# A change to a kernel

A Trainium2 kernel in Tile. Each change is traced through the code before it is run; then its result is given, and at the end why.

## The inputs

From the reference program:

~~~python
D_MODEL = 1024
BATCH = 1
SEQ = 256
DEPTH = 2
CTX_LEN = 256
GRID_W = 64
MLA_HEADS = 8
MLA_NOPE = 64
MLA_ROPE = 32
MLA_V = 64
MLA_QK = MLA_NOPE + MLA_ROPE
Q_LORA = 768
KV_LORA = 256
NA_HEADS = 8
NA_DIM = 64
NA_KH = 8
NA_KW = 16
D_FF = 4 * D_MODEL
N_BRANCH = 2
ROPE_BASE = 10000.0
ROPE_PAIRS = MLA_ROPE // 4
EPS = 1e-6
Q_BLOCK = 128
OFF_CQ = N_BRANCH * D_MODEL
OFF_CKV = OFF_CQ + Q_LORA
OFF_KR = OFF_CKV + KV_LORA
OFF_NA = OFF_KR + MLA_ROPE
IN_COLS = OFF_NA + 3 * NA_HEADS * NA_DIM
kernel_name = "hybrid_mla_natten_dit_trunk"
_drawn_inputs = setup_inputs
def setup_inputs(seed: int = 0) -> dict:
    key = jax.random.key(seed)
    ks = jax.random.split(key, 24)
    L = DEPTH
    gain = lambda k, n: 1.0 + _normal(k, (L, n), 0.1)
    return {
        "x": _normal(ks[0], (BATCH, SEQ, D_MODEL), 1.0),
        "c": _normal(ks[1], (BATCH, D_MODEL), 1.0),
        "ctx": _normal(ks[2], (BATCH, CTX_LEN, D_MODEL), 1.0),
        "c_ctx": _normal(ks[3], (D_MODEL,), 1.0),
        "w_ada": _normal(ks[4], (L, D_MODEL, 6 * D_MODEL), D_MODEL ** -0.5),
        "b_ada": _normal(ks[5], (L, 6 * D_MODEL), 0.02),
        "g_attn": gain(ks[6], D_MODEL),
        "w_in": _normal(ks[7], (L, D_MODEL, IN_COLS), D_MODEL ** -0.5),
        "g_qa": gain(ks[8], Q_LORA),
        "w_uq": _normal(ks[9], (L, Q_LORA, MLA_HEADS * MLA_QK), Q_LORA ** -0.5),
        "g_kva": gain(ks[10], KV_LORA),
        "w_ukv": _normal(ks[11], (L, KV_LORA, MLA_HEADS * (MLA_NOPE + MLA_V)), KV_LORA ** -0.5),
        "g_mla_q": gain(ks[12], MLA_QK),
        "g_mla_k": gain(ks[13], MLA_QK),
        "g_na_q": gain(ks[14], NA_DIM),
        "g_na_k": gain(ks[15], NA_DIM),
        "rpb": _normal(ks[16], (L, NA_HEADS, 2 * NA_KH - 1, 2 * NA_KW - 1), 0.1),
        "w_mla_o": _normal(ks[17], (L, MLA_HEADS * MLA_V, D_MODEL), (MLA_HEADS * MLA_V) ** -0.5),
        "w_na_o": _normal(ks[18], (L, NA_HEADS * NA_DIM, D_MODEL), (NA_HEADS * NA_DIM) ** -0.5),
        "w_out": _normal(ks[19], (L, D_MODEL, D_MODEL), D_MODEL ** -0.5),
        "g_mlp": gain(ks[20], D_MODEL),
        "w_ff1": _normal(ks[21], (L, D_MODEL, D_FF), D_MODEL ** -0.5),
        "w_ff2": _normal(ks[22], (L, D_FF, D_MODEL), D_FF ** -0.5),
    }
def setup_inputs(seed=0):
    import zlib
    import numpy as np
    out = dict(_drawn_inputs(seed))
    spreads = {}
    factors = {'g_attn': 3.37,
     'g_qa': 8.0,
     'g_kva': 3.461,
     'g_mla_q': 8.0,
     'g_mla_k': 8.0,
     'g_na_q': 8.0,
     'g_na_k': 8.0,
     'rpb': 8.0}
    for name, (base, spread) in spreads.items():
        noise = np.random.default_rng([zlib.crc32(name.encode()), seed]).standard_normal(out[name].shape)
        drawn = base * np.exp(spread * noise) if base else spread * noise
        out[name] = __import__('jax').numpy.asarray(drawn.astype(out[name].dtype))
    for name, factor in factors.items():
        out[name] = (out[name] * factor).astype(out[name].dtype)
    return out
~~~

## The kernel

This version passes the check below.

~~~python
from contextlib import ExitStack
import concourse.bass as bass
import concourse.tile as tile
from concourse import mybir
from concourse._compat import with_exitstack
F32 = mybir.dt.float32
F32R = mybir.dt.float32r
AF = mybir.ActivationFunctionType
ALU = mybir.AluOpType
AX = mybir.AxisListType.X
D = 1024
KD = 8
DEPTH = 2
LC = 256
LX = 256
TT = LC + LX
GW = 64
ROWS = LX // GW
NH = 8
NOPE = 64
RD = 32
HD = 64
QK = NOPE + RD
QL = 768
KVL = 256
DFF = 4096
OFF_CQ = 2 * D
OFF_CKV = OFF_CQ + QL
OFF_KR = OFF_CKV + KVL
OFF_NA = OFF_KR + RD
RW = 31
RPB = 15 * RW
EPS = 1e-6
NRAW, NHL, NTMP = 5, 3, 5
NG0 = 6
NSP = (3, 3, 3)
QSC = float(QK) ** -0.5
NSC = float(HD) ** -0.5
@with_exitstack
def trunk(ctx: ExitStack, tc, t):
    nc = tc.nc
    PSUM = bass.MemoryType.PSUM
    const = ctx.enter_context(tc.tile_pool(name="const", bufs=1))
    wp = ctx.enter_context(tc.tile_pool(name="w", bufs=1))
    act = ctx.enter_context(tc.tile_pool(name="act", bufs=1))
    sp = ctx.enter_context(tc.tile_pool(name="sp", bufs=1))
    pp = ctx.enter_context(tc.tile_pool(name="pp", bufs=1, space=PSUM))
    BANKS = {"A": 3, "B": 2, "C": 2, "D": 1}
    def ps(tag):
        return pp.tile([128, 512], F32, tag="ps" + tag, name="ps" + tag, bufs=BANKS[tag])
    cyc = [0]
    def psx():
        cyc[0] += 1
        return ps("ABACBAC"[cyc[0] % 7])
    ident = const.tile([128, 128], F32, name="ident")
    nc.sync.dma_start(out=ident, in_=t["ident"])
    rev = const.tile([128, 128], F32, name="rev")
    wmask = const.tile([128, GW], F32, name="wmask")
    ropec = const.tile([128, 2, 2, RD], F32, name="ropec")
    ropeq = const.tile([128, DEPTH, 2, 2, RD], F32, name="ropeq")
    gqr = const.tile([128, DEPTH, RD], F32, name="gqr")
    gkr = const.tile([128, DEPTH, RD], F32, name="gkr")
    gcm = const.tile([QK, DEPTH], F32, name="gcm")
    gcn = const.tile([128, DEPTH], F32, name="gcn")
    def bc(ap2d):
        return bass.AP(tensor=ap2d.tensor, offset=ap2d.offset, ap=[[0, 128]] + list(ap2d.ap))
    ones = const.tile([128, 3], F32, name="ones")
    nc.vector.memset(ones[:, 0:1], 1.0 / D)
    nc.vector.memset(ones[:, 1:2], 1.0 / QL)
    nc.vector.memset(ones[:, 2:3], 1.0 / KVL)
    mhalf = const.tile([128, 1], F32, name="mhalf")
    nc.vector.memset(mhalf, -0.5)
    NPR = 48 + 8 + 8 + 6 + 2
    prow = [const.tile([NPR, 128], F32, name=f"prow{l}") for l in range(DEPTH)]
    crow = const.tile([16, 128], F32, name="crow")
    pT = const.tile([128, DEPTH, NPR], F32, name="pT")
    cT = const.tile([128, 16], F32, name="cT")
    xT_d = tc.dram_tile([128, KD, TT], F32, name="xT_d")
    g_d = tc.dram_tile([128, 16, TT], F32, name="g_d")
    def mm3(out, sh, sl, mh, ml, first, last):
        nc.tensor.matmul(out, sh, mh, start=first, stop=False)
        nc.tensor.matmul(out, sh, ml, start=False, stop=False)
        nc.tensor.matmul(out, sl, mh, start=False, stop=last)
    def raw_tile():
        return wp.tile([128, 1024], F32, tag="raw", name="raw", bufs=NRAW)
    def hl_tile():
        hi = wp.tile([128, 1024], F32R, tag="whi", name="whi", bufs=NHL)
        lo = wp.tile([128, 1024], F32R, tag="wlo", name="wlo", bufs=NHL)
        return hi, lo
    def v3(tl, k, n):
        return tl[:, : k * n].rearrange("p (k n) -> p k n", k=k)
    def wraw(w, k0, kc, c0, cols, alt=None):
        raw = v3(alt() if alt else raw_tile(), kc, cols)
        nc.sync.dma_start(
            out=raw,
            in_=w[k0 * 128:(k0 + kc) * 128, c0:c0 + cols].rearrange("(k p) f -> p k f", p=128),
        )
        return raw
    def wsplit(src, k, n):
        hi, lo = hl_tile()
        hi, lo = v3(hi, k, n), v3(lo, k, n)
        nc.scalar.activation(out=hi, in_=src, func=AF.Copy)
        nc.vector.tensor_tensor(out=lo, in0=src, in1=hi.bitcast(F32), op=ALU.subtract)
        return hi, lo
    def proj_a(w, k0, kc, f0, nf, moves, cols, evac, bank=None):
        mh, ml = moves
        N = cols.stop - cols.start
        per = 8 // kc
        for f in range(0, nf, per):
            raw = wraw(w, k0, kc, (f0 + f) * 128, per * 128)
            h, lo = wsplit(raw, kc, per * 128)
            for j in range(per):
                fs = slice(j * 128, (j + 1) * 128)
                o = (ps(bank[(f + j) % len(bank)]) if bank else psx())[:, :N]
                for k in range(kc):
                    mm3(o, h[:, k, fs], lo[:, k, fs], mh(k)[:, cols], ml(k)[:, cols], k == 0, k == kc - 1)
                evac(f + j, o)
                flush()
                if tick[0]:
                    ntick[0] += 1
                    if ntick[0] % tick[0] == 0 and len(fill) > keep[0]:
                        filler(1, "BC"[ntick[0] // tick[0] % 2])
    tick, ntick, keep = [0], [0], [0]
    def rsqrt(dst, src):
        n = 1
        for d in src.shape[1:]:
            n *= d
        e = mhalf[:, 0:1].to_broadcast([128, n])
        return nc.gpsimd.tensor_tensor(out=dst, in0=src, in1=e, op=ALU.pow)
    silu = const.tile([128, KD, 32], F32, name="silu")
    modT = [const.tile([128, 48, 2], F32, name=f"modT{l}") for l in range(DEPTH)]
    A1 = [const.tile([128, KD, 2], F32, name=f"A1_{l}") for l in range(DEPTH)]
    A2 = [const.tile([128, KD, 2], F32, name=f"A2_{l}") for l in range(DEPTH)]
    G1 = [const.tile([128, KD, 2], F32, name=f"G1_{l}") for l in range(DEPTH)]
    def ada_unit(l, j, f, bank="C", alt=None, defer=False):
        c0 = j * 8 + f
        o = ps(bank)
        for r in range(2):
            raw = wraw(t["w_ada"][l], r * 4, 4, c0 * 128, 256, alt)
            for g in range(4):
                k = r * 4 + g
                nc.tensor.matmul(
                    o[32 * g:32 * g + 32, :256], silu[:, k], raw[:, g],
                    start=(r == 0), stop=(r == 1),
                    tile_position=(0, 32 * g),
                )
        s = sp.tile([128, 256], F32, tag="ada", name="ada", bufs=2)
        nc.scalar.activation(out=s, in_=o[:, :256], func=AF.Copy)
        def second():
            o2 = ps(bank)
            for b in range(2):
                nc.tensor.transpose(o2[:, b * 128:(b + 1) * 128], s[:, b * 128:(b + 1) * 128], ident)
            m = modT[l][:, c0:c0 + 2, :]
            nc.vector.tensor_reduce(
                out=m, in_=o2[:, :256].rearrange("p (b g z) -> p b z g", b=2, g=4)[:, :, 0:2, :],
                op=ALU.add, axis=AX,
            )
            nc.vector.tensor_tensor(
                out=m, in0=m, in1=pT[:, l, c0:c0 + 2].unsqueeze(2).to_broadcast([128, 2, 2]), op=ALU.add)
            if j in (1, 4):
                go = 48 if j == 1 else 56
                A = (A1 if j == 1 else A2)[l]
                nc.vector.scalar_tensor_tensor(
                    out=A[:, f:f + 2, :], in0=m, scalar=1.0,
                    in1=pT[:, l, go + f:go + f + 2].unsqueeze(2).to_broadcast([128, 2, 2]),
                    op0=ALU.add, op1=ALU.mult)
            if j == 2:
                nc.vector.tensor_scalar(out=G1[l][:, f:f + 2, :], in0=m, scalar1=0.5, scalar2=None, op0=ALU.mult)
        if not defer:
            return second()
        ada_late.append(second)
    ada_late = []
    def r_tok(acc, T, col):
        nt = T // 128
        o = ps("D")
        for i in range(nt):
            nc.tensor.matmul(o[:, i:i + 1], acc[:, i * 128:(i + 1) * 128], ones[:, col:col + 1],
                             start=True, stop=True)
        ms = sp.tile([128, 4], F32, tag="ms", name="ms", bufs=2)
        nc.vector.tensor_scalar(out=ms[:, :nt], in0=o[:, :nt], scalar1=EPS, scalar2=None, op0=ALU.add)
        r = sp.tile([128, 4], F32, tag="rt", name="rt", bufs=4)
        rsqrt(r[:, :nt], ms[:, :nt])
        return r
    def r_bcast(r, T):
        o = ps("D")
        for i in range(T // 128):
            nc.tensor.matmul(o[:, i * 128:(i + 1) * 128], r[:, i:i + 1].to_broadcast([128, 128]), ident,
                             start=True, stop=True)
        return o
    def sumsq(xT, T):
        acc = sp.tile([128, TT], F32, tag="acc", name="acc", bufs=2)
        for k in range(KD):
            sq = sp.tile([128, TT], F32, tag="tmp", name="sq", bufs=NTMP)
            if k == 0:
                nc.scalar.activation(out=acc[:, :T], in_=xT[:, k, :], func=AF.Square)
            else:
                nc.scalar.activation(out=sq[:, :T], in_=xT[:, k, :], func=AF.Square)
                nc.vector.tensor_tensor(out=acc[:, :T], in0=acc[:, :T], in1=sq[:, :T], op=ALU.add)
        return acc
    def norm_apply(k, xT, R, A, SH, hh, hl, streams):
        T = streams[-1][1].stop
        u = sp.tile([128, TT], F32, tag="tmp", name="u", bufs=NTMP)
        for s, c in streams:
            nc.vector.scalar_tensor_tensor(out=u[:, c], in0=xT[:, k, c], scalar=A[:, k, s:s + 1],
                                           in1=R[:, c], op0=ALU.mult, op1=ALU.mult)
        for s, c in streams:
            nc.scalar.activation(out=hh[:, k, c], in_=u[:, c], func=AF.Identity, bias=SH[:, k, s:s + 1])
        for s, c in streams:
            nc.vector.scalar_tensor_tensor(out=hl[:, k, c], in0=u[:, c], scalar=SH[:, k, s:s + 1],
                                           in1=hh[:, k, c].bitcast(F32), op0=ALU.add, op1=ALU.subtract)
    def atile(tag, T=TT, dt=F32R, n=8):
        a = act.tile([128, 4096], dt, tag=tag, name=tag, bufs=2 if tag in "hG" else 1)
        return a[:, :n * T].rearrange("p (k n) -> p k n", k=n)
    def load_rows(l, eng):
        o = 0
        for src, n in ((t["b_ada"][l], 48), (t["g_attn"][l], 8), (t["g_mlp"][l], 8), (t["g_qa"][l], 6),
                       (t["g_kva"][l], 2)):
            eng.dma_start(out=prow[l][o:o + n, :], in_=src.rearrange("(r q) -> r q", q=128))
            o += n
    def rows_t(l):
        o = ps("D")
        nc.tensor.transpose(o[:, :NPR], prow[l], ident[:NPR, :NPR])
        nc.vector.tensor_copy(pT[:, l, :], o[:, :NPR])
    warm = const.tile([128, 1], F32, name="warm")
    nc.scalar.activation(out=warm, in_=mhalf, func=AF.Exp)
    nc.sync.dma_start(out=crow[0:8, :], in_=t["c"][0].rearrange("(r q) -> r q", q=128))
    nc.sync.dma_start(out=crow[8:16, :], in_=t["c_ctx"].rearrange("(r q) -> r q", q=128))
    pre_ctx = ExitStack()
    xpool = pre_ctx.enter_context(tc.tile_pool(name="pre", bufs=1))
    xT = xpool.tile([128, KD, TT], F32, name="xT")
    gcm2 = xpool.tile([NOPE, DEPTH], F32, name="gcm2")
    gcn2 = xpool.tile([128, DEPTH], F32, name="gcn2")
    xrow = act.tile([128, 4096], F32, tag="G", name="xrow", bufs=2).rearrange("p (i d) -> p i d", i=4)
    for i in range(4):
        src = t["ctx"] if i < 2 else t["x"]
        nc.gpsimd.dma_start(out=xrow[:, i], in_=src[0, (i % 2) * 128:(i % 2 + 1) * 128, :])
    load_rows(0, nc.scalar)
    o = ps("D")
    nc.tensor.transpose(o[:, :16], crow, ident[:16, :16])
    nc.vector.tensor_copy(cT, o[:, :16])
    nc.vector.memset(silu, 0.0)
    e = const.tile([128, 16], F32, name="e")
    nc.scalar.activation(out=e, in_=cT, func=AF.Exp, scale=-1.0)
    nc.vector.tensor_scalar(out=e, in0=e, scalar1=1.0, scalar2=None, op0=ALU.add)
    nc.vector.reciprocal(out=e, in_=e)
    for z in range(2):
        cs = slice(8 - 8 * z, 16 - 8 * z)
        nc.vector.tensor_tensor(out=silu[:, :, z], in0=cT[:, cs], in1=e[:, cs], op=ALU.mult)
    rows_t(0)
    def late_consts():
        dma = nc.gpsimd.dma_start
        dma(out=gqr, in_=bc(t["g_mla_q"][:, NOPE:QK]))
        dma(out=gkr, in_=bc(t["g_mla_k"][:, NOPE:QK]))
        dma(out=ropec, in_=t["rope"])
        dma(out=gcm[0:NOPE, :], in_=t["g_mla_q"][:, 0:NOPE].rearrange("l d -> d l"))
        dma(out=gcm2, in_=t["g_mla_k"][:, 0:NOPE].rearrange("l d -> d l"))
        for z in (0, HD):
            dma(out=gcn[z:z + HD, :], in_=t["g_na_q"].rearrange("l d -> d l"))
            dma(out=gcn2[z:z + HD, :], in_=t["g_na_k"].rearrange("l d -> d l"))
        dma(out=rev, in_=t["rev"])
        dma(out=wmask, in_=t["wmask"])
        load_rows(1, nc.gpsimd)
        keep, v = tc.keep_in_program_order, nc.vector
        keep(v.memset(gcm[NOPE:QK, :], 1.0))
        keep(v.tensor_scalar(out=gqr, in0=gqr, scalar1=QSC, scalar2=None, op0=ALU.mult))
        keep(v.scalar_tensor_tensor(out=gcm[0:NOPE], in0=gcm[0:NOPE], scalar=QSC, in1=gcm2, op0=ALU.mult, op1=ALU.mult))
        keep(v.scalar_tensor_tensor(out=gcn, in0=gcn, scalar=NSC, in1=gcn2, op0=ALU.mult, op1=ALU.mult))
        for l in range(DEPTH):
            keep(v.tensor_tensor(out=ropeq[:, l].rearrange("p a b d -> p (a b) d"),
                                 in0=ropec.rearrange("p a b d -> p (a b) d"),
                                 in1=gqr[:, l, :].unsqueeze(1).to_broadcast([128, 4, RD]), op=ALU.mult))
    ss0 = const.tile([128, 4], F32, name="ss0")
    for i in range(4):
        junk = xpool.tile([128, D], F32, tag="junk", name="junk", bufs=1)
        nc.scalar.activation(out=junk, in_=xrow[:, i], func=AF.Square, accum_out=ss0[:, i:i + 1])
    nc.vector.tensor_scalar(out=ss0, in0=ss0, scalar1=1.0 / D, scalar2=EPS, op0=ALU.mult, op1=ALU.add)
    r0 = sp.tile([128, 4], F32, tag="rt", name="rt", bufs=4)
    r0_ins = rsqrt(r0, ss0)
    R0p = r_bcast(r0, TT)
    R0 = sp.tile([128, TT], F32, tag="acc", name="R0", bufs=2)
    nc.scalar.activation(out=R0, in_=R0p, func=AF.Copy)
    def load_xT(k):
        o = ps("CD"[k % 2])
        for i in range(4):
            nc.tensor.transpose(o[:, i * 128:(i + 1) * 128], xrow[:, i, k * 128:(k + 1) * 128], ident)
        if k % 2:
            nc.vector.tensor_copy(xT[:, k, :], o)
        else:
            nc.scalar.activation(out=xT[:, k, :], in_=o, func=AF.Copy)
    spare = act.tile([128, 6144], F32, tag="M", name="spare", bufs=1).rearrange("p (i n) -> p i n", i=6)
    nalt = [0]
    def alt():
        nalt[0] += 1
        return spare[:, nalt[0] % 6]
    both = [(0, slice(0, LC)), (1, slice(LC, TT))]
    fill = []
    def filler(n, bank="C"):
        flush()
        for _ in range(min(n, len(fill))):
            ada_unit(*fill.pop(0), bank, None, True)
    def spare_fill(n):
        n = min(n, len(fill))
        if n:
            sp_ = act.tile([128, 6144], F32, tag="M", name="spare", bufs=1).rearrange("p (i n) -> p i n", i=6)
            left = list(range(6))
            for _ in range(n):
                ada_unit(*fill.pop(0), "C", lambda: sp_[:, left.pop(0)])
    def flush():
        while ada_late:
            ada_late.pop(0)()
    for l in range(DEPTH):
        last = l == DEPTH - 1
        c_lat = slice(LC, TT)
        c_all = slice(0, TT)
        c_q = c_lat if last else c_all
        TQ = c_q.stop - c_q.start
        q0 = c_q.start // 128
        nq = TQ // 128
        w_in = t["w_in"][l]
        SH1, SH2, GT2 = modT[l][:, 0:8, :], modT[l][:, 24:32, :], modT[l][:, 40:48, :]
        if l == 0:
            R = R0
        else:
            acc = sumsq(xT, TT)
            R = r_bcast(r_tok(acc, TT, 0), TT)
            spare_fill(NSP[2])
        hh, hl = atile("h"), atile("h")
        cqp = [ps("A"), ps("A"), ps("A"), ps("B"), ps("B"), ps("C") if l else ps("C")]
        for kk in range(0, KD, 2):
            def ada2(k):
                if l == 0 and k < KD:
                    ada_unit(0, 1, k, "C", alt)
                    ada_unit(0, 0, k, "D", alt)
            if kk == 0:
                ada2(0)
            raws = [wraw(w_in, k, 1, OFF_CQ, QL) for k in (kk, kk + 1)]
            if l == 0 and kk == 0:
                for k in range(KD):
                    load_xT(k)
            ada2(kk + 2)
            for k, raw in zip((kk, kk + 1), raws):
                norm_apply(k, xT, R, A1[l], SH1, hh, hl, both)
                wh, wl = wsplit(raw, 1, QL)
                for f in range(6):
                    fs = slice(f * 128, (f + 1) * 128)
                    mm3(cqp[f][:, :TQ], wh[:, 0, fs], wl[:, 0, fs], hh[:, k, c_q], hl[:, k, c_q],
                        k == 0, k == KD - 1)
        if l == 0:
            fill += [(0, j, f) for j in (2, 4, 3, 5) for f in range(0, 8, 2)]
            fill += [(1, j, f) for j in (1, 0, 2, 4, 3, 5) for f in range(0, 8, 2)]
        if l == 0:
            with tc.issue_after(r0_ins.ins):
                late_consts()
        nc.sync.dma_start(out=xT_d, in_=xT)
        pre_ctx.close()
        ap_ctx = ExitStack()
        ap = ap_ctx.enter_context(tc.tile_pool(name=f"attn{l}", bufs=1))
        ch, cl = atile("G"), atile("G")
        def lat_evac(f, g, src, cols, acc, first):
            n = cols.stop - cols.start
            sq = acc if first else sp.tile([128, TT], F32, tag="tmp", name="sq", bufs=NTMP)
            nc.scalar.activation(out=sq[:, :n], in_=src, func=AF.Square)
            if not first:
                nc.vector.tensor_tensor(out=acc[:, :n], in0=acc[:, :n], in1=sq[:, :n], op=ALU.add)
            nc.scalar.activation(out=ch[:, f, cols], in_=src, func=AF.Copy, scale=g)
            nc.vector.scalar_tensor_tensor(out=cl[:, f, cols], in0=src, scalar=g,
                                           in1=ch[:, f, cols].bitcast(F32), op0=ALU.mult, op1=ALU.subtract)
        acck = sp.tile([128, TT], F32, tag="acc", name="acck", bufs=2)
        def ckv_evac(f, o):
            lat_evac(6 + f, pT[:, l, 70 + f:71 + f], o, c_all, acck, f == 0)
        mqk = act.tile([128, 6144], F32, tag="M", name="mqk", bufs=1)
        mqk = mqk.rearrange("p (t h d) -> p t h d", t=8, h=NH)
        mq, mk = mqk[:, 0:4], mqk[:, 4:8]
        mv = ap.tile([128, 4, NH, HD], F32, tag="v", name="mv", bufs=1)
        kr = ap.tile([128, 4, RD], F32, tag="kr", name="kr", bufs=1)
        krs = ap.tile([128, 4], F32, tag="krs", name="krs", bufs=1)
        def proj_b(load, nk, act_h, act_l, toks, N, evac):
            tiles = [load(i) for i in range(nk)]
            total = sum(len(x[2]) for x in tiles)
            for p0 in range(0, len(toks), 2):
                pair = toks[p0:p0 + 2]
                outs = [ps("A")[:, :N] for _ in pair]
                n = 0
                for wh, wl, ks in tiles:
                    for j, k in enumerate(ks):
                        for o, tk in zip(outs, pair):
                            cs = slice(tk * 128, (tk + 1) * 128)
                            mm3(o, act_h(k)[:, cs], act_l(k)[:, cs], wh[:, j], wl[:, j], n == 0, n == total - 1)
                        n += 1
                for o, tk in zip(outs, pair):
                    evac(tk, o)
        H = lambda k: hh[:, k]
        Lo = lambda k: hl[:, k]
        def loader(w, k0, c0, W, kper, kc):
            def f(i):
                raw = wraw(w, k0 + i * kper, kper, c0, W)
                h, lo = wsplit(raw, kper, W)
                return h, lo, list(range(i * kper, (i + 1) * kper))
            return f
        def small(tag, n=8, bufs=4):
            return sp.tile([128, n], F32, tag=tag, name=tag, bufs=bufs)
        def sqt():
            return sp.tile([128, TT], F32, tag="tmp", name="sq", bufs=NTMP)
        def head_ss(dst, src, n, dim, scale=1.0):
            sq = sqt()[:, :n * dim].rearrange("p (h d) -> p h d", h=n)
            nc.scalar.activation(out=sq, in_=src, func=AF.Square, scale=scale)
            nc.vector.tensor_reduce(out=dst, in_=sq, op=ALU.add, axis=AX)
        def fin_r(dst, ss, dim):
            nc.gpsimd.tensor_scalar(out=ss, in0=ss, scalar1=1.0 / dim, scalar2=EPS, op0=ALU.mult, op1=ALU.add)
            rsqrt(dst, ss)
        def hstat(name):
            return ap.tile([128, 4, NH], F32, name=name)
        def rope(z, tab, lt, n):
            a = sp.tile([128, 256], F32, tag="ro", name="ro", bufs=2)[:, :n * RD].rearrange("p (h d) -> p h d", h=n)
            b = sp.tile([128, 256], F32, tag="ro", name="ro", bufs=2)[:, :n * RD].rearrange("p (h d) -> p h d", h=n)
            cs = tab[:, lt, 0, :].unsqueeze(1).to_broadcast([128, n, RD])
            sn = tab[:, lt, 1, :].unsqueeze(1).to_broadcast([128, n, RD])
            nc.gpsimd.tensor_tensor(out=a, in0=z, in1=cs, op=ALU.mult)
            nc.gpsimd.tensor_tensor(out=b, in0=z, in1=sn, op=ALU.mult)
            for half in range(2):
                zz = z[:, :, half * 16:(half + 1) * 16]
                aa = a[:, :, half * 16:(half + 1) * 16]
                bb = b[:, :, half * 16:(half + 1) * 16]
                nc.gpsimd.tensor_tensor(out=zz[:, :, 0:8], in0=aa[:, :, 0:8], in1=bb[:, :, 8:16], op=ALU.add)
                nc.gpsimd.tensor_tensor(out=zz[:, :, 8:16], in0=aa[:, :, 8:16], in1=bb[:, :, 0:8], op=ALU.add)
        def kr_evac(o):
            z = sp.tile([128, TT], F32, tag="tmp", name="krT", bufs=NTMP)
            nc.scalar.activation(out=z[:RD, :], in_=o[:RD, :], func=AF.Copy)
            o2 = ps("D")
            for tk in range(4):
                nc.tensor.transpose(o2[:, tk * RD:(tk + 1) * RD], z[:RD, tk * 128:(tk + 1) * 128], ident[:RD, :RD])
            o2 = o2[:, :4 * RD].rearrange("p (t d) -> p t d", t=4)
            sq = sqt()[:, :4 * RD].rearrange("p (t d) -> p t d", t=4)
            nc.scalar.activation(out=sq, in_=o2, func=AF.Square)
            nc.vector.tensor_reduce(out=krs, in_=sq, op=ALU.add, axis=AX)
            nc.vector.tensor_tensor(out=kr, in0=o2, in1=gkr[:, l, :].unsqueeze(1).to_broadcast([128, 4, RD]),
                                    op=ALU.mult)
            for lt in range(2):
                rope(kr[:, 2 + lt:3 + lt, :], ropec, lt, 1)
        proj_a(w_in, 0, KD, OFF_CKV // 128, 3, (H, Lo), c_all, lambda f, o: ckv_evac(f, o) if f < 2 else kr_evac(o),
               "CDC")
        accq = sp.tile([128, TT], F32, tag="acc", name="accq", bufs=2)
        for f in range(6):
            lat_evac(f, pT[:, l, 64 + f:65 + f], cqp[f][:, :TQ], c_q, accq, f == 0)
        rq = r_tok(accq, TQ, 1)
        rk = r_tok(acck, TT, 2)
        def gate_evac(f, o):
            g = sp.tile([128, TT], F32, tag="tmp", name="g", bufs=NTMP)
            nc.scalar.activation(out=g[:, :TQ], in_=o, func=AF.Tanh, scale=0.5)
            nc.scalar.dma_start(out=g_d[:, f, :TQ], in_=g[:, :TQ])
        ngate = [0]
        def gates(n, bank="A"):
            for _ in range(n):
                f = ngate[0]
                proj_a(w_in, 0, KD, f, 1, (H, Lo), c_q, lambda _, o: gate_evac(f, o), bank)
                ngate[0] += 1
                if l == 0:
                    filler(1, "A")
        qrs, krr, krz = hstat("qrs"), hstat("krr"), hstat("krz")
        def q_stat(tk):
            fin_r(qrs[:, tk, :], qrs[:, tk, :], QK)
            nc.gpsimd.tensor_scalar(out=qrs[:, tk, :], in0=qrs[:, tk, :], scalar1=rq[:, tk - q0:tk - q0 + 1],
                                    scalar2=0.0, op0=ALU.mult, op1=ALU.add)
        def q_fin(tk):
            z = mq[:, tk, :, NOPE:QK]
            if tk >= 2:
                rope(z, ropeq[:, l], tk - 2, NH)
            else:
                nc.gpsimd.tensor_tensor(out=z, in0=z, in1=gqr[:, l, :].unsqueeze(1).to_broadcast([128, NH, RD]),
                                        op=ALU.mult)
        def k_stat(tk):
            ss = krr[:, tk, :]
            nc.gpsimd.tensor_scalar(out=ss, in0=ss, scalar1=krs[:, tk:tk + 1], scalar2=0.0, op0=ALU.add, op1=ALU.add)
            fin_r(krr[:, tk, :], ss, QK)
            nc.gpsimd.tensor_scalar(out=krz[:, tk, :], in0=krr[:, tk, :], scalar1=rk[:, tk:tk + 1], scalar2=0.0,
                                    op0=ALU.mult, op1=ALU.add)
        for h0, n in ((0, 3), (3, 3), (6, 2)):
            def evac(tk, o):
                dst = mq[:, tk, h0:h0 + n, :]
                nc.scalar.activation(out=dst, in_=o.rearrange("p (h d) -> p h d", h=n), func=AF.Copy)
                head_ss(qrs[:, tk, h0:h0 + n], dst, n, QK, rq[:, tk - q0:tk - q0 + 1])
                if h0 == 6:
                    q_stat(tk)
            proj_b(loader(t["w_uq"][l], 0, h0 * QK, n * QK, 3, 2), 2, lambda k: ch[:, k], lambda k: cl[:, k],
                   list(range(q0, 4)), n * QK, evac)
        for hf in range(2):
            def evac(tk, o):
                hs = slice(hf * 4, (hf + 1) * 4)
                src = o.rearrange("p (h d) -> p h d", h=4)
                rs = rk[:, tk:tk + 1]
                dst = mk[:, tk, hs, 0:NOPE]
                nc.vector.tensor_copy(dst, src[:, :, 0:NOPE])
                nc.scalar.activation(out=mv[:, tk, hs, :], in_=src[:, :, NOPE:128], func=AF.Copy, scale=rs)
                head_ss(krr[:, tk, hs], dst, 4, NOPE, rs)
                if hf == 1:
                    k_stat(tk)
            proj_b(loader(t["w_ukv"][l], 0, hf * 512, 512, 2, 1), 1, lambda k: ch[:, 6 + k], lambda k: cl[:, 6 + k],
                   [0, 1, 2, 3], 512, evac)
        def k_fin(tk):
            z = mk[:, tk, :, 0:NOPE]
            nc.gpsimd.tensor_tensor(out=z, in0=z, in1=krz[:, tk, :].unsqueeze(2).to_broadcast([128, NH, NOPE]),
                                    op=ALU.mult)
            nc.gpsimd.tensor_tensor(out=mk[:, tk, :, NOPE:QK], in0=kr[:, tk, :].unsqueeze(1).to_broadcast([128, NH, RD]),
                                    in1=krr[:, tk, :].unsqueeze(2).to_broadcast([128, NH, RD]), op=ALU.mult)
        for tk in range(4):
            k_fin(tk)
        for tk in range(q0, 4):
            q_fin(tk)
        gates(NG0, "B")
        def qk_tile():
            return ap.tile([128, 512], F32R, tag="qk", name="qk", bufs=8)
        def split_ps(hi, lo, src, g=None):
            if g is None:
                nc.scalar.activation(out=hi, in_=src, func=AF.Copy)
                nc.vector.tensor_tensor(out=lo, in0=src, in1=hi.bitcast(F32), op=ALU.subtract)
            else:
                nc.scalar.activation(out=hi, in_=src, func=AF.Copy, scale=g)
                nc.vector.scalar_tensor_tensor(out=lo, in0=src, scalar=g, in1=hi.bitcast(F32),
                                               op0=ALU.mult, op1=ALU.subtract)
        def prep_mla(h):
            o = ps("C")
            for tk in range(q0, 4):
                nc.tensor.transpose(o[:QK, tk * 128:(tk + 1) * 128], mq[:, tk, h, :], ident)
            qh, ql = qk_tile(), qk_tile()
            split_ps(qh[:QK, c_q], ql[:QK, c_q], o[:QK, c_q], gcm[:, l:l + 1])
            o = ps("C")
            for tk in range(4):
                nc.tensor.transpose(o[:QK, tk * 128:(tk + 1) * 128], mk[:, tk, h, :], ident)
            kh, kl = qk_tile(), qk_tile()
            split_ps(kh[:QK, :], kl[:QK, :], o[:QK, :])
            return qh, ql, kh, kl, h
        def score_mla(o, p, tk, K):
            qh, ql, kh, kl, _ = p
            cs = slice(tk * 128, (tk + 1) * 128)
            mm3(o, qh[:QK, cs], ql[:QK, cs], kh[:QK, :K], kl[:QK, :K], True, True)
        na_pair = {}
        def prep_na(h):
            if h % 2 == 0:
                cs = slice(h * HD, (h + 2) * HD)
                o = ps("C")
                for tk in range(q0, 4):
                    nc.tensor.transpose(o[:, tk * 128:(tk + 1) * 128], nqk[:, tk, cs], rev if tk >= 2 else ident)
                qh, ql = qk_tile(), qk_tile()
                split_ps(qh[:, c_q], ql[:, c_q], o[:, c_q], gcn[:, l:l + 1])
                o = ps("C")
                for tk in range(4):
                    nc.tensor.transpose(o[:, tk * 128:(tk + 1) * 128], nqk[:, 4 + tk, cs], ident)
                kh, kl = qk_tile(), qk_tile()
                split_ps(kh, kl, o)
                na_pair[0] = (qh, ql, kh, kl)
            bias = ap.tile([128, 2, ROWS, GW], F32, tag="bias", name="bias", bufs=2)
            for row in range(ROWS):
                src = bass.AP(tensor=t["rpb"].tensor, offset=(l * NH + h) * RPB + (7 - row) * RW + 15 - (GW - 1),
                              ap=[[1, GW], [RW, ROWS], [1, GW]])
                pr = (row % 2) * 64
                nc.sync.dma_start(out=bias[pr:pr + 64, row // 2], in_=src)
            nc.gpsimd.tensor_tensor(out=bias.rearrange("p a i j -> p (a i) j"), in0=bias.rearrange("p a i j -> p (a i) j"),
                                    in1=wmask.unsqueeze(1).to_broadcast([128, 2 * ROWS, GW]), op=ALU.add)
            return na_pair[0] + (bias, (h % 2) * HD)
        def score_na(o, p, tk, K):
            qh, ql, kh, kl, bias, z = p
            cs = slice(tk * 128, (tk + 1) * 128)
            zs = slice(z, z + HD)
            mm3(o, qh[zs, cs], ql[zs, cs], kh[zs, :K], kl[zs, :K], True, True)
            if tk >= 2:
                b = bias[:, tk - 2].rearrange("p i j -> p (i j)")
                nc.vector.tensor_tensor(out=o[:, LC:TT], in0=o[:, LC:TT], in1=b, op=ALU.add)
        def soft(p, score, toks, K, perm):
            P = []
            for tk in toks:
                o = ps("B")[:, :K]
                score(o, p, tk, K)
                nm = small("nm", 1)
                nc.vector.tensor_reduce(out=nm, in_=o, op=ALU.max, axis=AX, negate=True)
                pt = ap.tile([128, TT], F32, tag="P", name="P", bufs=4)
                s = small("sm", 1)
                sc = 1.0
                if score is score_mla:
                    sc = qrs[:, tk, p[4]:p[4] + 1]
                    nm2 = small("nm2", 1)
                    nc.vector.tensor_tensor(out=nm2, in0=nm, in1=sc, op=ALU.mult)
                    nm = nm2
                nc.scalar.activation(out=pt[:, :K], in_=o, func=AF.Exp, bias=nm, scale=sc, accum_out=s)
                ri = small("ri", 1)
                nc.vector.reciprocal(out=ri, in_=s)
                nc.vector.tensor_scalar(out=pt[:, :K], in0=pt[:, :K], scalar1=ri, scalar2=None, op0=ALU.mult)
                P.append(pt)
            out = []
            for kp in range(K // 256):
                o = ps("C")
                for kt in range(2):
                    for i, pt in enumerate(P):
                        nc.tensor.transpose(o[:, kt * 256 + i * 128:kt * 256 + (i + 1) * 128],
                                            pt[:, (kp * 2 + kt) * 128:(kp * 2 + kt + 1) * 128], perm if K == TT else ident)
                pT_ = ap.tile([128, 2, 256], F32, tag="PT", name="PT", bufs=4)
                if kp == 0:
                    nc.scalar.activation(out=pT_, in_=o.rearrange("p (a n) -> p a n", a=2), func=AF.Copy)
                else:
                    nc.vector.tensor_copy(pT_, o.rearrange("p (a n) -> p a n", a=2))
                out.append(pT_)
            return out
        def attend(prep, score, vsel, ev, perm):
            groups = ([] if last else [([0, 1], LC, 0)]) + [([2, 3], TT, 1)]
            nxt = prep(0)
            for hp in range(NH // 2):
                pa = nxt
                pb = prep(2 * hp + 1)
                yo = ps("D")
                for gi, (toks, K, st) in enumerate(groups):
                    ta = soft(pa, score, toks, K, perm)
                    if gi == len(groups) - 1 and hp < NH // 2 - 1:
                        nxt = prep(2 * hp + 2)
                    tb = soft(pb, score, toks, K, perm)
                    oc = slice(st * 256, (st + 1) * 256)
                    nkt = K // 128
                    for kt in range(nkt):
                        def av(z, tr):
                            return nc.tensor.matmul(
                                yo[z * 64:(z + 1) * 64, oc], vsel(kt, 2 * hp + z), tr[kt // 2][:, kt % 2, :],
                                start=kt == 0, stop=kt == nkt - 1, tile_position=(0, z * 64))
                        first = av(1, tb)
                        with tc.issue_after(first.ins):
                            av(0, ta)
                ev(hp, yo[:, c_q])
        yv = act.tile([128, 4096], F32, tag="G", name="yv", bufs=2)
        y1 = yv[:, :2048].rearrange("p (k n) -> p k n", k=4)
        nv = yv[:, 2048:].rearrange("p (t n) -> p t n", t=4)
        def ev_y1(hp, o):
            nc.scalar.activation(out=y1[:, hp, c_q], in_=o, func=AF.Copy)
        attend(prep_mla, score_mla, lambda kt, h: mv[:, kt, h, :], ev_y1, ident)
        nqk = act.tile([128, 4096], F32, tag="G", name="nqk", bufs=2).rearrange("p (t n) -> p t n", t=8)
        nrs = ap.tile([128, 8, NH], F32, name="nrs")
        def chunk_na(part, half, toks):
            def evac(tk, o):
                cs = slice(half * 256, (half + 1) * 256)
                if part == 2:
                    nc.scalar.activation(out=nv[:, tk, cs], in_=o, func=AF.Copy)
                    return
                i = 4 * part + tk
                nc.scalar.activation(out=nqk[:, i, cs], in_=o, func=AF.Copy)
                head_ss(nrs[:, i, half * 4:half * 4 + 4], nqk[:, i, cs].rearrange("p (h d) -> p h d", h=4), 4, HD)
                if half == 1:
                    fin_r(nrs[:, i, :], nrs[:, i, :], HD)
                    z = nqk[:, i, :].rearrange("p (h d) -> p h d", h=NH)
                    nc.gpsimd.tensor_tensor(out=z, in0=z, in1=nrs[:, i, :].unsqueeze(2).to_broadcast([128, NH, HD]),
                                            op=ALU.mult)
            proj_b(loader(w_in, 0, OFF_NA + part * 512 + half * 256, 256, 4, 8), 2, H, Lo, toks, 256, evac)
        for part in (1, 0, 2):
            for half in range(2):
                chunk_na(part, half, list(range(q0, 4)) if part == 0 else [0, 1, 2, 3])
        ym = act.tile([128, 6144], F32R, tag="M", name="ym", bufs=1).rearrange("p (z k n) -> p z k n", z=3, k=4)
        nc.scalar.activation(out=ym[:, 2, :, c_q], in_=y1[:, :, c_q], func=AF.Copy)
        def ev_y2(hp, o):
            nc.scalar.activation(out=ym[:, 0, hp, c_q], in_=o, func=AF.Copy)
            nc.vector.tensor_tensor(out=ym[:, 1, hp, c_q], in0=o, in1=ym[:, 0, hp, c_q].bitcast(F32), op=ALU.subtract)
        attend(prep_na, score_na, lambda kt, h: nv[:, kt, h * HD:(h + 1) * HD], ev_y2, rev)
        gates(16 - ngate[0])
        ap_ctx.close()
        po_ctx = ExitStack()
        po = po_ctx.enter_context(tc.tile_pool(name=f"post{l}", bufs=1))
        xT = po.tile([128, KD, TQ], F32, name="xT")
        nc.scalar.dma_start(out=xT, in_=xT_d[:, :, c_q])
        gh, gl = atile("h", TQ), atile("h", TQ)
        y1l = po.tile([128, 4096], F32R, tag="fl", name="y1l", bufs=1)[:, :2048].rearrange("p (k n) -> p k n", k=4)
        for k in range(4):
            nc.vector.tensor_tensor(out=y1l[:, k, c_q], in0=y1[:, k, c_q], in1=ym[:, 2, k, c_q].bitcast(F32),
                                    op=ALU.subtract)
        wa, wb = t["w_mla_o"][l], t["w_na_o"][l]
        ys = ((lambda k: ym[:, 2, k, c_q], lambda k: y1l[:, k, c_q]), (lambda k: ym[:, 0, k, c_q], lambda k: ym[:, 1, k, c_q]))
        for f in range(0, 8, 2):
            wab = [wsplit(wraw(w_, 0, 4, f * 128, 256), 4, 256) for w_ in (wa, wb)]
            for j in range(2):
                zs = [None, None]
                fs = slice(j * 128, (j + 1) * 128)
                g2 = po.tile([128, 2, TT], F32, tag="g2", name="g2", bufs=2)
                nc.scalar.dma_start(out=g2[:, :, :TQ], in_=g_d[:, f + j:f + j + 9:8, :TQ])
                for b in (1, 0):
                    (h, lo), (yh, yl) = wab[b], ys[b]
                    o = psx()[:, :TQ]
                    for k in range(4):
                        mm3(o, h[:, k, fs], lo[:, k, fs], yh(k), yl(k), k == 0, k == 3)
                    zs[b] = o
                for b in range(2):
                    nc.vector.scalar_tensor_tensor(out=g2[:, b, :TQ], in0=g2[:, b, :TQ], scalar=1.0, in1=zs[b],
                                                   op0=ALU.add, op1=ALU.mult)
                m = sp.tile([128, TT], F32, tag="tmp", name="m", bufs=NTMP)
                nc.gpsimd.tensor_tensor(out=m[:, :TQ], in0=g2[:, 0, :TQ], in1=g2[:, 1, :TQ], op=ALU.add)
                nc.scalar.activation(out=gh[:, f + j, :], in_=m[:, :TQ], func=AF.Copy)
                nc.gpsimd.tensor_tensor(out=gl[:, f + j, :], in0=m[:, :TQ], in1=gh[:, f + j, :].bitcast(F32),
                                        op=ALU.subtract)
        streams = [(1, slice(0, LX))] if last else both
        loc = slice(0, TQ)
        def res_add(gate):
            def f_(f, o):
                for s, c in streams:
                    nc.vector.scalar_tensor_tensor(out=xT[:, f, c], in0=o[:, c], scalar=gate[:, f, s:s + 1],
                                                   in1=xT[:, f, c], op0=ALU.mult, op1=ALU.add)
            return f_
        proj_a(t["w_out"][l], 0, KD, 0, 8, (lambda k: gh[:, k], lambda k: gl[:, k]), loc, res_add(G1[l]))
        acc = sumsq(xT, TQ)
        R = r_bcast(r_tok(acc, TQ, 0), TQ)
        if l == 0:
            rows_t(1)
        spare_fill(NSP[l])
        mh, ml = atile("G", TQ), atile("G", TQ)
        for k in range(KD):
            norm_apply(k, xT, R, A2[l], SH2, mh, ml, streams)
        def ff1(g):
            if g % 2 == 1:
                ah, al = atile("h", TQ), atile("h", TQ)
            else:
                ah = act.tile([128, 4096], F32R, tag="M", name="fa", bufs=1)[:, :8 * TQ].rearrange("p (k n) -> p k n", k=8)
                al = po.tile([128, 4096], F32R, tag="fl", name="fl", bufs=1)[:, :8 * TQ].rearrange("p (k n) -> p k n", k=8)
            def ev(f, o):
                r = sp.tile([128, TT], F32, tag="tmp", name="r", bufs=NTMP)
                nc.scalar.activation(out=r[:, :TQ], in_=o, func=AF.Relu)
                s = sp.tile([128, TT], F32, tag="tmp", name="s", bufs=NTMP)
                nc.vector.tensor_tensor(out=s[:, :TQ], in0=r[:, :TQ], in1=r[:, :TQ], op=ALU.mult)
                nc.scalar.activation(out=ah[:, f, :], in_=s[:, :TQ], func=AF.Copy)
                nc.gpsimd.tensor_tensor(out=al[:, f, :], in0=s[:, :TQ], in1=ah[:, f, :].bitcast(F32), op=ALU.subtract)
            proj_a(t["w_ff1"][l], 0, KD, g * 8, 8, (lambda k: mh[:, k], lambda k: ml[:, k]), loc, ev)
            return ah, al
        if last:
            xo = [po.tile([128, D], F32, tag="xo", name="xo", bufs=2) for _ in range(2)]
        def emit_out(f):
            o = ps("C")
            for i in range(2):
                nc.tensor.transpose(o[:, i * 128:(i + 1) * 128], xT[:, f, i * 128:(i + 1) * 128], ident)
            for i in range(2):
                nc.vector.tensor_copy(xo[i][:, f * 128:(f + 1) * 128], o[:, i * 128:(i + 1) * 128])
                if f % 4 == 3:
                    cs = slice((f - 3) * 128, (f + 1) * 128)
                    (nc.sync, nc.scalar)[i].dma_start(out=t["out"][0, i * 128:(i + 1) * 128, cs], in_=xo[i][:, cs])
        def ff2(g, a):
            add = res_add(GT2)
            def ev(f, o):
                add(f, o)
                if last and g == 3 and f:
                    emit_out(f - 1)
            proj_a(t["w_ff2"][l], g * 8, 8, 0, 8, (lambda k: a[0][:, k], lambda k: a[1][:, k]), loc, ev)
            if last and g == 3:
                emit_out(KD - 1)
        tick[0], keep[0] = (2, NSP[1] + NSP[2]) if l == 0 else (0, 0)
        prev = ff1(0)
        for g in range(1, 4):
            cur = ff1(g)
            ff2(g - 1, prev)
            prev = cur
        ff2(3, prev)
        flush()
        tick[0] = 0
        pre_ctx = po_ctx
    po_ctx.close()
_INS = ["x", "c", "ctx", "c_ctx", "w_ada", "b_ada", "g_attn", "w_in", "g_qa", "w_uq", "g_kva", "w_ukv",
        "g_mla_q", "g_mla_k", "g_na_q", "g_na_k", "rpb", "w_mla_o", "w_na_o", "w_out", "g_mlp", "w_ff1", "w_ff2"]
def _consts():
    import numpy as np
    pairs = RD // 4
    inv = (np.float32(10000.0) ** (-np.arange(pairs, dtype=np.float32) / np.float32(pairs))).astype(np.float32)
    tok = np.arange(LX)
    ar = (tok // GW).astype(np.float32)[:, None] * inv
    ac = (tok % GW).astype(np.float32)[:, None] * inv
    cr, sr, cc, sc = (f(a).astype(np.float32) for a in (ar, ac) for f in (np.cos, np.sin))
    C = np.concatenate([cr, cr, cc, cc], 1)
    S = np.concatenate([sr, -sr, sc, -sc], 1)
    rope = np.stack([C, S], 1).reshape(2, 128, 2, RD).transpose(1, 0, 2, 3)
    col = np.arange(GW)
    st = np.clip(col - 8, 0, GW - 16)
    ok = (col[None, :] >= st[:, None]) & (col[None, :] < st[:, None] + 16)
    m = np.where(ok, np.float32(0), np.float32(-1e30)).astype(np.float32)[::-1]
    z = np.zeros((GW, GW), np.float32)
    j = np.eye(GW, dtype=np.float32)[::-1]
    return {
        "ident": np.eye(128, dtype=np.float32),
        "rev": np.ascontiguousarray(np.block([[j, z], [z, j]]), np.float32),
        "rope": np.ascontiguousarray(rope, np.float32),
        "wmask": np.ascontiguousarray(np.concatenate([m, m], 0)),
    }
def kernel(**inputs):
    import numpy as _np
    import concourse.bacc as _bacc
    import concourse.tile as _tile
    from concourse import mybir as _mybir
    from concourse.bass_utils import run_bass_kernel_spmd as _run
    nc = _bacc.Bacc("TRN2", target_bir_lowering=False, num_devices=1)
    arrays, t = {}, {}
    src = {n: _np.ascontiguousarray(inputs[n]) for n in _INS}
    src.update(_consts())
    for name, a in src.items():
        arrays[f"in_{name}_dram"] = a
        t[name] = nc.dram_tensor(f"in_{name}_dram", a.shape, _mybir.dt.from_np(a.dtype), kind="ExternalInput").ap()
    t["out"] = nc.dram_tensor("out_0_dram", (1, LX, D), F32, kind="ExternalOutput").ap()
    with _tile.TileContext(nc) as tc:
        trunk(tc, t)
    r = _run(nc, [arrays], core_ids=[0])
    return r.results[0]["out_0_dram"]
~~~

## The check

Each version is built for the chip and then run in the instruction-level simulator with its race detector on. The run must end, and the outputs must be finite and agree with the reference within bounds. A version can fail by a data race, a semaphore race, a deadlock, NaN or inf, wrong values, a read of memory that it has not written, or a refusal by the build. The simulator fills memory that was never written with NaN and refuses most reads of bytes that still belong to an earlier tile. Tile gives a tile its slot at its first write; tiles of one tag take their slots in the order in which the code first writes them, while other ready work may be reordered; a deadlock over slots is found when the kernel is built.

## Change 1, to the kernel above

~~~diff
--- before.py
+++ after.py
@@ -298,13 +298,21 @@
         flush()
         for _ in range(min(n, len(fill))):
             ada_unit(*fill.pop(0), bank, None, True)
-    def spare_fill(n):
+    def rms_x(xT, T, n):
         n = min(n, len(fill))
+        left = list(range(6))
         if n:
             sp_ = act.tile([128, 6144], F32, tag="M", name="spare", bufs=1).rearrange("p (i n) -> p i n", i=6)
-            left = list(range(6))
-            for _ in range(n):
+        def unit():
+            if len(left) > 6 - 2 * n:
                 ada_unit(*fill.pop(0), "C", lambda: sp_[:, left.pop(0)])
+        acc = sumsq(xT, T)
+        unit()
+        r = r_tok(acc, T, 0)
+        unit()
+        R = r_bcast(r, T)
+        unit()
+        return R
     def flush():
         while ada_late:
             ada_late.pop(0)()
@@ -321,9 +329,7 @@
         if l == 0:
             R = R0
         else:
-            acc = sumsq(xT, TT)
-            R = r_bcast(r_tok(acc, TT, 0), TT)
-            spare_fill(NSP[2])
+            R = rms_x(xT, TT, NSP[2])
         hh, hl = atile("h"), atile("h")
         cqp = [ps("A"), ps("A"), ps("A"), ps("B"), ps("B"), ps("C") if l else ps("C")]
         for kk in range(0, KD, 2):
@@ -426,6 +432,10 @@
         def kr_evac(o):
             z = sp.tile([128, TT], F32, tag="tmp", name="krT", bufs=NTMP)
             nc.scalar.activation(out=z[:RD, :], in_=o[:RD, :], func=AF.Copy)
+            krT.append(z)
+        krT = []
+        def kr_tok():
+            z = krT[0]
             o2 = ps("D")
             for tk in range(4):
                 nc.tensor.transpose(o2[:, tk * RD:(tk + 1) * RD], z[:RD, tk * 128:(tk + 1) * 128], ident[:RD, :RD])
@@ -483,6 +493,8 @@
                     q_stat(tk)
             proj_b(loader(t["w_uq"][l], 0, h0 * QK, n * QK, 3, 2), 2, lambda k: ch[:, k], lambda k: cl[:, k],
                    list(range(q0, 4)), n * QK, evac)
+            if h0 == 0:
+                kr_tok()
         for hf in range(2):
             def evac(tk, o):
                 hs = slice(hf * 4, (hf + 1) * 4)
@@ -659,7 +671,6 @@
         po_ctx = ExitStack()
         po = po_ctx.enter_context(tc.tile_pool(name=f"post{l}", bufs=1))
         xT = po.tile([128, KD, TQ], F32, name="xT")
-        nc.scalar.dma_start(out=xT, in_=xT_d[:, :, c_q])
         gh, gl = atile("h", TQ), atile("h", TQ)
         y1l = po.tile([128, 4096], F32R, tag="fl", name="y1l", bufs=1)[:, :2048].rearrange("p (k n) -> p k n", k=4)
         for k in range(4):
@@ -668,6 +679,8 @@
         wa, wb = t["w_mla_o"][l], t["w_na_o"][l]
         ys = ((lambda k: ym[:, 2, k, c_q], lambda k: y1l[:, k, c_q]), (lambda k: ym[:, 0, k, c_q], lambda k: ym[:, 1, k, c_q]))
         for f in range(0, 8, 2):
+            if f == 4:
+                nc.scalar.dma_start(out=xT, in_=xT_d[:, :, c_q])
             wab = [wsplit(wraw(w_, 0, 4, f * 128, 256), 4, 256) for w_ in (wa, wb)]
             for j in range(2):
                 zs = [None, None]
@@ -697,11 +710,9 @@
                                                    in1=xT[:, f, c], op0=ALU.mult, op1=ALU.add)
             return f_
         proj_a(t["w_out"][l], 0, KD, 0, 8, (lambda k: gh[:, k], lambda k: gl[:, k]), loc, res_add(G1[l]))
-        acc = sumsq(xT, TQ)
-        R = r_bcast(r_tok(acc, TQ, 0), TQ)
         if l == 0:
             rows_t(1)
-        spare_fill(NSP[l])
+        R = rms_x(xT, TQ, NSP[l])
         mh, ml = atile("G", TQ), atile("G", TQ)
         for k in range(KD):
             norm_apply(k, xT, R, A2[l], SH2, mh, ml, streams)
~~~

### Trace

1. The hunks, in the diff's order.
- `spare_fill(n)` becomes `rms_x(xT, T, n)`. It touches tag "M", banks "C" and "D", list `fill`, and tags "acc", "tmp", "ms", "rt", "ada".
- At the layer start for l = 1, `R = rms_x(xT, TT, NSP[2])`.
- `kr_evac` now stops after copying to `z` (tag "tmp") and appends it to `krT`. `kr_tok` holds the rest: a bank "D" tile, `krs`, `kr`, tags "tmp" and "ro".
- `kr_tok()` is called after the first `w_uq` pass, `h0 == 0`.
- The load of the post-attention `xT` from `xT_d` moves into the output loop at `f == 4`.
- After `w_out`, `rows_t(1)` comes before `rms_x(xT, TQ, NSP[l])`.

2. Unit count in `rms_x`. With `NSP = (3, 3, 3)` and n = 3, `left` has 6 entries and the guard is `len(left) > 0`. Each `ada_unit` runs `for r in range(2)` and calls `alt` once per trip, so the lengths before the three calls are 6, 4 and 2. All three run, and `left` ends empty with no pop from an empty list. For n = 1 the guard is 6 > 4, then 4 > 4, so one unit runs. For n = 0 it is 6 > 6, so `sp_`, unbound then, is never reached. Each `sp_[:, i]` is [128, 1024], which `v3(..., 4, 256)` fills exactly, so every byte the matmul reads comes from the DMA of the same trip.

3. Which units are these, and are their inputs ready? `fill` holds 16 units of layer 0 and 24 of layer 1. The 16 gates of l = 0 each call `filler(1, "A")`, taking all 16. The last deferred `second` is run by `flush()` in the `w_out` `proj_a`, after its first `evac`. That unit is (0, 5, 6), which feeds `GT2`, not the `G1` that this evac reads. The post-attention call of l = 0 then takes (1,1,0), (1,1,2), (1,1,4). Their `second` reads `pT[:, 1, ...]`, written by `rows_t(1)`. Is that write ahead of the read? The new order is `rows_t(1)` and then `R = rms_x(...)`, so yes. The transpose's source `prow[1]` is filled by `load_rows(1, nc.gpsimd)` in `late_consts`, much earlier.

4. The later units. After those three, 21 remain. The feed-forward ticks stop at `len(fill) > keep[0]` with keep 6; 64 outputs over a tick of 2 give 32 chances for 15 units. Six remain: (1,3,4), (1,3,6), (1,5,0), (1,5,2), (1,5,4), (1,5,6). Three go at the start of l = 1 and three after its `w_out`. `SH2` of layer 1 (j = 3) is complete at the layer start, and `GT2` (j = 5) is complete before `ff2`. So moving units around `r_tok` leaves no modulation value unwritten.

5. Bank "D" in `rms_x`. D has one slot. The order is `r_tok`'s tile, read by the DVE add, then `r_bcast`'s tile, held until the eight `norm_apply` calls finish. The three units use "C" only, both for `o` and `o2`. Could a unit after `r_bcast` need D, while the norm waits on that unit? `ada_unit(..., "C", ...)` uses `ps(bank)` twice and never D. `rows_t(1)` also takes D, now before `r_tok`; its DVE copy into `pT` releases it. No cycle here.

6. Tag "M", one slot. After `w_out` of l = 0 the previous owner is `ym`, last read in the output loop, already issued; the next is `fa` of `ff1(0)`. At the start of l = 1 the previous is `fa` of g = 2, read by `ff2(2)`, and the next is `mqk`. First writes stay in code order: spare before `fa`, spare before `mqk`. The units' results leave through tag "ada" and `modT`, so the spare is released without waiting on the norm.

7. `kr_tok`'s name and values. `krT = []` is made afresh each layer, before `proj_a` calls `kr_evac` at f = 2; `krT[0]` is that layer's `z`. The writer is the ACT copy to `z[:RD, :]`, and only `z[:RD, ...]` is read. `krs` is first read in `k_stat`, called under `hf == 1` in the later `w_ukv` loop; `kr` is first read in `k_fin`. Both come after `kr_tok()` in code, so the reads get their producers.

8. Does `z` live too long in a tag of five slots? Between its write and `kr_tok` come five "tmp" tiles from `lat_evac` (f = 1..5) and one `sqt()` per token of the first pass, four or two. If slots were handed round in strict rotation, the fifth tile after `z` would want `z`'s slot, while `kr_tok` wants bank D after `r_tok(accq, ...)`, which needs that fifth tile: a cycle. Is rotation the rule? Allocation is from a pool of free slots, and the kernel already depends on this: `cqp[5]` keeps one of two "C" banks across `ada2(4)` and the "CDC" projection, which take many C tiles meanwhile. So `z` pins one slot and the other four turn over: each `sq` is released by its DVE add or reduce. The cycle does not form.

9. Bank D around `kr_tok`. The order of D first writes is now `proj_a` f = 1, `rq`, `rk`, `o2`, then `yo` in `attend`. `rk` needs `acck`, complete from f = 0 and 1. `o2` needs `rk`'s tile read by the DVE, and nothing in `rq` or `rk` needs `kr`. The released tile puts a semaphore-guarded DVE read between the full-height matmul and the 32-row transpose into the same bank. ACT and DVE then both read `o2`; they are same-bank accesses that Tile serializes. The operands are unchanged: DVE takes one PSUM input, and Pool works on SBUF only.

10. The moved load. `range(0, 8, 2)` hits f = 4 once per layer. Who reads this `xT` first? `res_add` in the `w_out` `proj_a`, after the loop. Nothing in the loop reads `xT`. The tile has shape [128, 8, TQ], matching `xT_d[:, :, c_q]` for TQ 512 and 256. The source was written by `nc.sync.dma_start(out=xT_d, in_=xT)` earlier in the layer, and the dependency is tracked on the DRAM tile. For l = 1, `xT_d` is overwritten only after the l = 0 load has been read, also tracked. In code the load on the ACT queue stands behind `gh` copies and `g2` loads that do not depend on it. The pool's tile set is unchanged, so space does not grow.

11. Weighing. No operand becomes illegal, no value loses its writer, and no slot cycle was formed. The riskiest new access is the late read of `z`, closed by the five-slot free pool and by `ones` matmuls of `rq` and `rk` not needing `kr`. A pass is forecast; the residual doubt is slot handling of the pinned "tmp" tile.

Verdict before the run: it passes the check (chance of passing: 88 in 100).

### Result

The version passed the check.

## Why change 1 passed

A near version read memory that it had not written, or went out of bounds:

~~~text
RuntimeError: Attempt to read data for sbuf tensor pT_89 (id: 20) accessed memory that's uninitialized
~~~

From that version to this one:

~~~diff
--- before.py
+++ after.py
@@ -711,7 +711,7 @@
             return f_
         proj_a(t["w_out"][l], 0, KD, 0, 8, (lambda k: gh[:, k], lambda k: gl[:, k]), loc, res_add(G1[l]))
-        R = rms_x(xT, TQ, NSP[l])
         if l == 0:
             rows_t(1)
+        R = rms_x(xT, TQ, NSP[l])
         mh, ml = atile("G", TQ), atile("G", TQ)
         for k in range(KD):
~~~

The change could most easily have broken at layer 0's call after `w_out`. There `rms_x(xT, TQ, NSP[l])` issues units (1,1,0), (1,1,2) and (1,1,4) with no defer, so `second()` runs inside each `ada_unit` and reads `pT[:, l, c0:c0 + 2]` with l = 1. For j = 1 it also reads `pT[:, l, go + f:go + f + 2]`.

The only writer of that half of `pT` is `rows_t(1)`, by `nc.vector.tensor_copy(pT[:, l, :], o[:, :NPR])`. In the passing version it stands before `R = rms_x(xT, TQ, NSP[l])`. The old code also kept it before `spare_fill(NSP[l])`.

The near version differs only in that order. Its message names `pT_89` as uninitialized, which fits: `rows_t(0)` had written only the layer 0 half. That one of these three units made the read is likely, since the message names no instruction.

The deciding rule, from the code and the message: Tile follows accesses in the order in which the code makes them, so a read placed before its only writer gets no producer.

The late read of `z` holds because a released "tmp" slot returns to a free pool, and `rq` and `rk` need nothing from `kr`.

On a chip. No chip run of this version is shown, and a pass in the simulator leaves that open.

The trace in hindsight. Step 3 decided it: "Is that write ahead of the read? The new order is `rows_t(1)` and then `R = rms_x(...)`, so yes." It named the units, the half of `pT` and the writer that the near version's message turns on. One clause of step 7 is inexact: `kr` is first read by `rope`, inside `kr_tok` after its write, and `k_fin` is only its first reader outside; the conclusion stands. The counts hold when redone: 16 units taken by 16 gates, 24 - 3 = 21, 15 taken in 32 chances, six left, and `left` at 6, 4, 2. Step 11 ranked the pinned `z` as riskiest; the near version shows that the `pT` order is at least as fragile. The pass settles for this build the slot doubts of steps 5, 6 and 8.

To carry over. When work is folded into a helper that issues several units, list what each unit reads and check that the writer of exactly that slice, here one layer's half of `pT`, still comes before the helper's call.
